# A change to a kernel

A Trainium2 kernel in Tile for eight cores. Each change is traced through the code before it is run; then its result is given, and at the end why.

## The inputs

From the reference program:

~~~python
D_MODEL = 2048
BATCH = 1
SEQ = 256
DEPTH = 2
N_MIXERS = 2
N_POOL_LAYERS = (DEPTH + 1) // 2
N_ATTN_LAYERS = DEPTH // 2
POOL_WINDOWS = (2, 4, 8, 16)
N_POOL_GROUPS = len(POOL_WINDOWS)
POOL_GROUP = D_MODEL // N_POOL_GROUPS
DIFF_HEAD_DIM = 128
N_DIFF_HEADS = D_MODEL // (2 * DIFF_HEAD_DIM)
V_HEAD_DIM = 2 * DIFF_HEAD_DIM
Q_BLOCK = 128
D_FF = int(math.ceil((8 * D_MODEL / 3) / 256) * 256)
RMS_EPS = 1e-6
kernel_name = "hybrid_pool_diffattn_alibi_swiglu"
_drawn_inputs = setup_float32
def setup_float32(seed: int = 0) -> dict:
    key = jax.random.key(0)
    ks = jax.random.split(key, 20)
    f32 = jnp.float32
    D = D_MODEL
    def nrm(k, shape, fan_in):
        return jax.random.normal(k, shape, f32) * (fan_in ** -0.5)
    def gain(k, shape):
        return 1.0 + 0.02 * jax.random.normal(k, shape, f32)
    return {
        "x": jax.random.normal(ks[0], (BATCH, SEQ, D), f32),
        "norm_mix": gain(ks[1], (DEPTH, D)),
        "norm_ffn": gain(ks[2], (DEPTH, D)),
        "pool_w": nrm(ks[3], (N_POOL_LAYERS, N_POOL_GROUPS, POOL_GROUP, POOL_GROUP), POOL_GROUP),
        "pool_scale": gain(ks[4], (N_POOL_LAYERS, D)),
        "w_qkv": nrm(ks[5], (N_ATTN_LAYERS, D, 3 * D), D),
        "lambda_q1": 0.1 * jax.random.normal(ks[6], (N_ATTN_LAYERS, DIFF_HEAD_DIM), f32),
        "lambda_k1": 0.1 * jax.random.normal(ks[7], (N_ATTN_LAYERS, DIFF_HEAD_DIM), f32),
        "lambda_q2": 0.1 * jax.random.normal(ks[8], (N_ATTN_LAYERS, DIFF_HEAD_DIM), f32),
        "lambda_k2": 0.1 * jax.random.normal(ks[9], (N_ATTN_LAYERS, DIFF_HEAD_DIM), f32),
        "subln_g": gain(ks[10], (N_ATTN_LAYERS, V_HEAD_DIM)),
        "w_o": nrm(ks[11], (N_ATTN_LAYERS, D, D), D),
        "w_gate": nrm(ks[12], (DEPTH, D, D_FF), D),
        "w_up": nrm(ks[13], (DEPTH, D, D_FF), D),
        "w_down": nrm(ks[14], (DEPTH, D_FF, D), D_FF),
        "final_norm": gain(ks[15], (D,)),
    }
def setup_float32(seed=0):
    import zlib
    import numpy as np
    out = dict(_drawn_inputs(seed))
    spreads = {}
    factors = {'norm_ffn': 3.201,
     'pool_scale': 3.328,
     'lambda_k2': 2.774,
     'subln_g': 6.351,
     'final_norm': 2.749}
    for name, (base, spread) in spreads.items():
        noise = np.random.default_rng([zlib.crc32(name.encode()), seed]).standard_normal(out[name].shape)
        drawn = base * np.exp(spread * noise) if base else spread * noise
        out[name] = __import__('jax').numpy.asarray(drawn.astype(out[name].dtype))
    for name, factor in factors.items():
        out[name] = (out[name] * factor).astype(out[name].dtype)
    return out
def setup_inputs():
    return {k: jnp.asarray(v).astype(jnp.bfloat16) for k, v in setup_float32(0).items()}
~~~

## The kernel

This version passes the check below.

~~~python
import math
from contextlib import ExitStack
import ml_dtypes
import numpy as np
import concourse.bass as bass
from concourse import mybir
BF = mybir.dt.bfloat16
F32 = mybir.dt.float32
ALU = mybir.AluOpType
ACTF = mybir.ActivationFunctionType
AX = mybir.AxisListType
ET = mybir.EngineType
D = 2048
S = 256
DFF = 5632
FS = DFF // 8
NK = D // 128
EPS = 1e-6
WINDOWS = (2, 4, 8, 16)
LAMBDA_INIT = 0.8 - 0.6 * math.exp(-0.3 * 1)
NEG = -1.0e30
def input_shard_spec():
    ax = ("core_a", "core_b", "hbm")
    pair = ("core_a", "core_b")
    return {
        "x": (None, None, pair),
        "norm_mix": (None, pair),
        "norm_ffn": (None, ax),
        "pool_w": (None, pair, None, "hbm"),
        "pool_scale": (None, ax),
        "w_o": (None, None, ax),
        "w_gate": (None, None, ax),
        "w_up": (None, None, ax),
        "w_down": (None, None, ax),
        "final_norm": (ax,),
    }
def _tables():
    bf = ml_dtypes.bfloat16
    pool = np.zeros((8, 128, 2, S), np.float32)
    for c in range(8):
        w = WINDOWS[c // 2]
        a = np.zeros((S, S), np.float32)
        for t in range(S):
            lo = max(0, t - w + 1)
            a[t, lo : t + 1] = 1.0 / min(t + 1, w)
        a -= np.eye(S, dtype=np.float32)
        pool[c] = a.T.reshape(2, 128, S).transpose(1, 0, 2)
    bias = np.zeros((8, 2, 2, S), np.float32)
    for c in range(8):
        sl = 2.0 ** (-(c + 1))
        pos = np.arange(S, dtype=np.float32)
        bias[c, 0, 0] = -sl * pos
        bias[c, 1, 0] = 1.0
        bias[c, 0, 1] = 1.0
        bias[c, 1, 1] = sl * pos
    cst = np.zeros((128, 256), np.float32)
    cst[:, :128] = np.eye(128)
    cst[:, 128:] = np.where(np.arange(128)[None, :] > np.arange(128)[:, None], NEG, 0.0)
    return pool.astype(bf), bias.astype(bf), cst.astype(bf)
UP = (5, 0, 1, 2, 3, 4)
DOWN = (0, 1, 2, 5, 3, 4)
def kernel(tc, ins, outs):
    nc = tc.nc
    pool_np, bias_np, cst_np = _tables()
    pool_tab = nc.inline_tensor(pool_np, name="pool_tab")
    bias_tab = nc.inline_tensor(bias_np, name="bias_tab")
    cst_tab = nc.inline_tensor(cst_np, name="cst_tab")
    x = ins["x"]
    out = outs[0]
    groups = [list(range(8))]
    pid = nc.sync.partition_id()
    pid_pe = nc.tensor.partition_id()
    pid_dve = nc.vector.partition_id()
    with (
        tc.sbuf_pool(name="wp", bufs=1) as wp,
        tc.sbuf_pool(name="ap", bufs=1) as apool,
        tc.sbuf_pool(name="tp", bufs=2) as tp,
        tc.psum_pool(name="pp", bufs=8) as pp,
        tc.manual_schedule(),
        ExitStack() as stack,
    ):
        def bank(dtype=F32):
            return pp.tile([128, 512 if dtype == F32 else 1024], dtype, tag="bank", name="bank")
        def at(shape, dtype, name, tag=None):
            return apool.tile(shape, dtype, name=name, tag=tag or name)
        def bfv(ap):
            return ap.bitcast(BF)
        xt = at([128, 2, 512], BF, "xt")
        xg = [xt[:, b, :] for b in range(2)]
        pw = at([128, 4, 256], BF, "pw")
        pt = at([128, 2, S], BF, "pt")
        cst = at([128, 256], BF, "cst")
        v0 = at([4, 128], BF, "v0")
        v1 = at([6, 128], BF, "v1")
        v2 = at([8, 128], BF, "v2")
        fg = at([1, 256], BF, "fg")
        brow = at([128, 2, S], BF, "brow")
        nc.scalar.dma_start(out=cst[:], in_=cst_tab[:, :])
        nc.sync.dma_start(out=xt[:], in_=x[0, :, :].rearrange("(b p) f -> p b f", p=128))
        nc.sync.dma_start(out=v0[:], in_=ins["norm_mix"][0, :].rearrange("(a p) -> a p", p=128))
        nc.sync.dma_start(out=pw[:], in_=ins["pool_w"][0, 0, :, :].rearrange("(a p) f -> p a f", p=128))
        evA = [at([128, 8, 128], F32, f"evA{j}") for j in range(2)]
        evB = [at([128, 8, 128], F32, f"evB{j}") for j in range(2)]
        evO = [at([128, 8, 128], F32, f"evO{b}") for b in range(2)]
        evs = [at([128, 8, 2], F32, f"evs{i}") for i in range(6)]
        ag = [at([128, 8, 128], F32, f"ag{i}") for i in range(6)]
        cc = stack.enter_context(
            tc.collective(
                replica_groups=groups, shared_outs=[t[:] for t in (*evA, *evB, *evO, *evs, *ag)], sems=31
            )
        )
        sems = list(cc.sems)
        nc.gpsimd.dma_start(out=v1[0:4, :], in_=ins["norm_ffn"].rearrange("l (a p) -> (l a) p", p=128))
        nc.gpsimd.dma_start(out=v1[4:6, :], in_=ins["pool_scale"][0, :].rearrange("(a p) -> a p", p=128))
        def gather(dst, src):
            s = sems.pop(0)
            inc = cc.remote_dma_broadcast_einops(dst, src, remote_sem=s, repeat="R p f -> S p R f")
            cc.wait_inc(s, inc, acquire=[dst])
        ident = cst[:, 0:128]
        cmask = cst[:, 128:256]
        wsrc = at([128, 512], BF, "wsrc")
        nc.vector.memset(wsrc[:], 0.0)
        dummy = at([128, 1], F32, "dummy")
        nc.vector.memset(dummy[:], 1.0)
        nc.scalar.activation(dummy[:], dummy[:], ACTF.Abs_reciprocal_sqrt)
        ones32 = at([128, 128], F32, "ones32")
        nc.vector.memset(ones32[:], 1.0)
        nc.vector.memset(brow[:], 0.0)
        epsc = at([128, 1], F32, "epsc")
        nc.vector.memset(epsc[:], EPS)
        onesb = at([128, 128], BF, "onesb")
        nc.vector.memset(onesb[:], 1.0)
        mhalf = at([128, 2], F32, "mhalf")
        nc.vector.memset(mhalf[:], -0.5)
        a5 = [at([128, 128], BF, f"a5_{b}") for b in range(2)]
        for b in range(2):
            nc.vector.memset(a5[b][:], 0.0)
        tail_off = nc.vector.snap((pid_dve % 2) * 64)
        ident32 = at([128, 128], F32, "ident32")
        def warm(n):
            pk = bank()
            for _ in range(n):
                nc.tensor.matmul(pk[:], wsrc[:, 0:128], wsrc[:], start=True, stop=True)
        warm(6)
        WINDOW = 5
        stream = []
        pending = []
        def sync_on(d, earlier, reason):
            tc.add_manual_dep(
                d.ins,
                earlier.ins.name,
                mybir.DependencyInfo(mybir.DependencyClass.Sync, mybir.DependencyReason.DATA),
                reason=reason,
            )
        def pump(n=None, after=None, window=WINDOW):
            for _ in range(len(pending) if n is None else n):
                d = pending.pop(0)()
                if after is not None:
                    sync_on(d, after, "weight loads leave room for an exchange")
                    after = None
                if len(stream) >= window:
                    sync_on(d, stream[-window], "bounded number of weight loads in flight")
                stream.append(d)
        def wload(get):
            def go():
                o, i = get()
                return nc.sync.dma_start(out=o, in_=i)
            pending.append(go)
        gu = [{}, {}]
        def plan_gu(l):
            for j in range(2):
                for r0 in range(0, 8, 2):
                    for i in range(2):
                        for h, nm in enumerate(("w_gate", "w_up")):
                            def get(j=j, r0=r0, i=i, h=h, nm=nm):
                                if i == 0 and h == 0:
                                    t = wp.tile([128, 2, 2, FS], BF, tag=f"gu_{j}_{r0}", name=f"gu{l}_{j}_{r0}")
                                    gu[l][(r0, j)] = t[:, 0, :, :]
                                    gu[l][(r0 + 1, j)] = t[:, 1, :, :]
                                src = ins[nm][l, :, :].rearrange("(r j p) f -> j p r f", j=2, p=128)
                                return gu[l][(r0 + i, j)][:, h, :], src[j, :, r0 + i, :]
                            wload(get)
        wd = [{}, {}]
        def plan_wd(l):
            w = ins["w_down"][l, :, :]
            for i in DOWN:
                for h in range(2):
                    def get(i=i, h=h):
                        if h == 0:
                            wd[l][i] = wp.tile([128, 8 if i < 5 else 4, 256], BF, tag=f"wd{i}", name=f"wd{l}_{i}")
                        t = wd[l][i]
                        if i < 5:
                            src = w.rearrange("(r f) c -> f r c", r=8)
                            return t[:, h * 4 : h * 4 + 4, :], src[i * 128 : i * 128 + 128, h * 4 : h * 4 + 4, :]
                        src = w.rearrange("(c two f) d -> two f c d", two=2, f=FS)
                        return t[h * 64 : h * 64 + 64, :, :], src[h, 640:704, :, :]
                    wload(get)
        wq = {}
        def plan_wq():
            for j in range(2):
                for r0 in range(0, 8, 2):
                    for h in range(3):
                        def get(j=j, r0=r0, h=h):
                            if h == 0:
                                t = wp.tile([128, 2, 3, 256], BF, name=f"wq_{j}_{r0}")
                                wq[r0, j, 0] = t
                                wq[(r0, j)] = t[:, 0, :, :]
                                wq[(r0 + 1, j)] = t[:, 1, :, :]
                            t = wq[r0, j, 0]
                            src = ins["w_qkv"][0, :, :].rearrange("(r j p) f -> j p r f", j=2, p=128)
                            return t[:, :, h, :], src[j, :, r0 : r0 + 2, bass.ds(pid * 256 + h * D, 256)]
                        wload(get)
        wo = {}
        def plan_wo():
            for q in range(4):
                def get(q=q):
                    if q == 0:
                        wo[0] = wp.tile([128, 8, 2, 256], BF, name="wo")
                    src = ins["w_o"][0, :, :].rearrange("(r e p) c -> p r e c", r=8, e=2)
                    return wo[0][:, 2 * q : 2 * q + 2, :, :], src[:, 2 * q : 2 * q + 2, :, :]
                wload(get)
        plan_gu(0)
        plan_wd(0)
        plan_wq()
        plan_wo()
        plan_gu(1)
        plan_wd(1)
        pump(3)
        nc.sync.dma_start(out=pt[:], in_=pool_tab[bass.ds(pid, 1), :, :, :].rearrange("o p b t -> p (o b) t"))
        pump(7)
        def rsqrt_mean(dst, ssq, n, name):
            tmp = tp.tile([128, 2], F32, tag="rs_tmp", name=name)
            w = ssq.shape[-1]
            nc.vector.tensor_scalar(tmp[:, :w], ssq, 1.0 / n, EPS, op0=ALU.mult, op1=ALU.add)
            nc.gpsimd.tensor_tensor(dst, tmp[:, :w], mhalf[:, :w], ALU.pow)
        obase = nc.tensor.snap((pid_pe % 2) * 256)
        pays = tp.tile([128, 2], F32, tag="pays", name="pays")
        j1 = tp.tile([128, 512], BF, tag="sq1", name="j1")
        nc.vector.scalar_tensor_tensor(
            j1[:], xg[0], 1.0, xg[0], ALU.mult, ALU.mult, accum_out=pays[:, 0:1]
        )
        j2 = tp.tile([128, 512], BF, tag="sq2", name="j2")
        nc.scalar.activation(j2[:], xg[1], ACTF.Square, accum_out=pays[:, 1:2])
        gather(evs[5][:], pays[:])
        xgT = at([128, 4, S], BF, "xgT")
        xoT = at([128, 2, S], F32, "xoT")
        hTg = at([128, 2, S], F32, "hTg")
        hT = at([128, 2, S], F32, "hT")
        gm = at([128, 4], F32, "gm")
        gv = at([128, 6], F32, "gv")
        sg0 = at([128, 2], F32, "sg0")
        g_ffn0, g_ffn1, p_scale = gv[:, 0:2], gv[:, 2:4], gv[:, 4:6]
        pxg = [bank(BF), bank(BF)]
        pv0 = bank(BF)
        pxo = bank(BF)
        pz = [bank(), bank()]
        pv = bank(BF)
        for b in range(2):
            for ct in range(4):
                nc.tensor.transpose(
                    pxg[b][:, ct * 128 : ct * 128 + 128], xg[b][:, ct * 128 : ct * 128 + 128], ident
                )
        nc.tensor.transpose(pv0[:, 0:4], v0[:], ident[:4, :4])
        for b in range(2):
            for oc in range(2):
                nc.tensor.transpose(
                    pxo[:, oc * 256 + b * 128 : oc * 256 + b * 128 + 128],
                    xg[b][:, bass.ds(obase + oc * 128, 128)],
                    ident,
                )
        warm(1)
        nc.vector.tensor_copy(gm[:], pv0[:, 0:4])
        for b in range(2):
            nc.vector.tensor_tensor(
                xgT[:, :, b * 128 : b * 128 + 128],
                pxg[b][:, 0:512].rearrange("p (c t) -> p c t", c=4),
                gm[:].unsqueeze(2).to_broadcast([128, 4, 128]),
                ALU.mult,
            )
        ssx = at([128, 2], F32, "ssx")
        rx = at([128, 2], F32, "rx")
        nc.vector.tensor_reduce(ssx[:], evs[5][:].rearrange("p r b -> p b r"), AX.X, ALU.add)
        nc.scalar.activation(rx[:], ssx[:], ACTF.Abs_reciprocal_sqrt, bias=epsc[:], scale=0.5 / D)
        zr = at([128, 2, 256], BF, "zr")
        for b in range(2):
            for ct in range(4):
                nc.tensor.matmul(
                    pz[b][:, 0:256],
                    xgT[:, ct, b * 128 : b * 128 + 128],
                    pw[:, ct, :],
                    start=(ct == 0),
                    stop=(ct == 3),
                )
            if b == 0:
                nc.tensor.transpose(pv[:, 0:6], v1[:], ident[:6, :6])
        nc.vector.tensor_copy(gv[:], pv[:, 0:6])
        nc.vector.tensor_tensor(sg0[:], p_scale, g_ffn0, ALU.mult)
        nc.scalar.activation(hTg[:, 0, :], pxo[:, 0:256], ACTF.Copy, scale=g_ffn0[:, 0:1])
        nc.vector.tensor_scalar(zr[:, 0, :], pz[0][:, 0:256], rx[:, 0:1], None, op0=ALU.mult)
        nc.scalar.activation(zr[:, 1, :], pz[1][:, 0:256], ACTF.Copy, scale=rx[:, 1:2])
        nc.scalar.activation(hTg[:, 1, :], pxo[:, 256:512], ACTF.Copy, scale=g_ffn0[:, 1:2])
        nc.scalar.copy(xoT[:].rearrange("p a t -> p (a t)"), pxo[:, 0:512])
        nc.scalar.activation(dummy[:], dummy[:], ACTF.Silu)
        py = [bank(), bank()]
        for oc in range(2):
            for kt in range(2):
                nc.tensor.matmul(
                    py[oc][:, 0:S], zr[:, kt, oc * 128 : oc * 128 + 128], pt[:, kt, :], start=(kt == 0), stop=(kt == 1)
                )
        def send_h(j, acc, g, ev):
            pay = tp.tile([128, 128], F32, tag=f"pay{j}", name=f"pay{j}")
            d = nc.vector.scalar_tensor_tensor(
                bfv(pay[:]), acc, g[:, j : j + 1], hTg[:, j, :], ALU.mult, ALU.add
            )
            gather(ev[j][:], pay[:])
            return d
        sent = [send_h(oc, py[oc][:, 0:S], sg0, evA) for oc in range(2)]
        pump(6, after=sent[0])
        nc.sync.dma_start(
            out=v2[6:8, :], in_=ins["norm_mix"][1, bass.ds((pid % 2) * 256, 256)].rearrange("(a p) -> a p", p=128)
        )
        nc.sync.dma_start(out=brow[0:2, :, :], in_=bias_tab[bass.ds(pid, 1), :, :, :].rearrange("o a b t -> a (o b) t"))
        pump(16 + 12)
        for oc in range(2):
            nc.vector.scalar_tensor_tensor(
                hT[:, oc, :], py[oc][:, 0:S], p_scale[:, oc : oc + 1], xoT[:, oc, :], ALU.mult, ALU.add
            )
        nc.gpsimd.dma_start(out=v2[0:2, :], in_=ins["subln_g"][0, :].rearrange("(a p) -> a p", p=128))
        for i, n in enumerate(("lambda_q1", "lambda_k1", "lambda_q2", "lambda_k2")):
            nc.gpsimd.dma_start(out=v2[2 + i : 3 + i, :], in_=ins[n][0:1, :])
        nc.gpsimd.dma_start(out=fg[:], in_=ins["final_norm"].rearrange("(o f) -> o f", o=1))
        def squares():
            sqt = tp.tile([128, 2, S], BF, tag="sqt", name="sqt")
            for j in range(2):
                nc.scalar.activation(sqt[:, j, :], hT[:, j, :], ACTF.Square)
            return sqt
        def send_ssq(sqt, dst):
            ps = bank()
            for b in range(2):
                for j in range(2):
                    nc.tensor.matmul(
                        ps[:, b : b + 1],
                        sqt[:, j, b * 128 : b * 128 + 128],
                        onesb[:, 0:1],
                        start=(j == 0),
                        stop=(j == 1),
                    )
            pays = tp.tile([128, 2], F32, tag="pays", name="pays")
            nc.vector.tensor_copy(pays[:], ps[:, 0:2])
            gather(dst[:], pays[:])
        def token_scales(es, name):
            ss = tp.tile([128, 2], F32, tag="ss", name=name + "ss")
            nc.vector.tensor_reduce(ss[:], es[:].rearrange("p r b -> p b r"), AX.X, ALU.add)
            rc = at([128, 2], F32, name + "rc")
            rsqrt_mean(rc[:], ss[:], D, name + "t")
            dg = tp.tile([128, 2, 128], F32, tag="dg", name=name + "dg")
            for b in range(2):
                nc.vector.tensor_scalar(dg[:, b, :], ident32[:], rc[:, b : b + 1], None, op0=ALU.mult)
            return rc, dg
        def rbc_matmul(dg):
            pb = bank()
            for b in range(2):
                nc.tensor.matmul(pb[:, b * 128 : b * 128 + 128], ones32[:], dg[:, b, :], start=True, stop=True)
            return pb
        def residual_gain(g):
            for j in range(2):
                nc.vector.tensor_scalar(hTg[:, j, :], hT[:, j, :], g[:, j : j + 1], None, op0=ALU.mult)
        agt = at([128, 4, S], BF, "agt")
        def ffn_up(l, ev, es, sqt, mid, pre):
            banks = {i: bank() for i in UP}
            w = gu[l]
            def mm(i, kt, first, last):
                h = bfv(ev[kt[1]][:, kt[0], :])
                if i == 5:
                    for b in range(2):
                        nc.tensor.matmul(
                            banks[5][:, b * 128 : b * 128 + 128],
                            h[:, b * 128 : b * 128 + 128],
                            w[kt][:, :, 640:704],
                            start=(first and b == 0),
                            stop=(last and b == 1),
                        )
                else:
                    f = i * 128
                    nc.tensor.matmul(banks[i][:, 0:256], w[kt][:, 0, f : f + 128], h, start=first, stop=False)
                    nc.tensor.matmul(banks[i][:, 256:512], w[kt][:, 1, f : f + 128], h, start=False, stop=last)
            for r in range(8):
                for i in UP:
                    mm(i, (r, 0), r == 0, False)
                if r == 1:
                    send_ssq(sqt, es)
                if r == 5:
                    mid()
            rc, dg = token_scales(es, f"f{l}")
            rb = at([128, S], F32, "rb")
            for r in range(pre):
                for i in UP:
                    mm(i, (r, 1), False, False)
            for n, i in enumerate(UP):
                for r in range(pre, 8):
                    mm(i, (r, 1), False, r == 7)
                if n == 0:
                    pb = rbc_matmul(dg)
                    for b in range(2):
                        sg = tp.tile([128, 64], BF, tag="sgt", name="sgt")
                        nc.scalar.activation(
                            sg[:], banks[5][:, b * 128 : b * 128 + 64], ACTF.Silu, scale=rc[:, b : b + 1]
                        )
                        nc.vector.scalar_tensor_tensor(
                            a5[b][:, bass.ds(tail_off, 64)],
                            banks[5][:, b * 128 + 64 : b * 128 + 128],
                            rc[:, b : b + 1],
                            sg[:],
                            ALU.mult,
                            ALU.mult,
                        )
                    nc.scalar.copy(rb[:], pb[:, 0:S])
                    continue
                if n == 2:
                    p5 = bank(BF)
                    for b in range(2):
                        nc.tensor.transpose(p5[:, b * 128 : b * 128 + 128], a5[b][:], ident)
                    pay5 = tp.tile([128, 128], F32, tag="pay5", name="pay5")
                    nc.vector.tensor_copy(bfv(pay5[:]), p5[:, 0:S])
                    gather(ag[5][:], pay5[:])
                t = tp.tile([128, 2, S], BF, tag="gu", name="gu")
                nc.vector.tensor_tensor(
                    t[:],
                    banks[i][:].rearrange("p (a t) -> p a t", a=2),
                    rb[:].unsqueeze(1).to_broadcast([128, 2, S]),
                    ALU.mult,
                )
                sg = tp.tile([128, S], BF, tag="sg", name="sg")
                nc.scalar.activation(sg[:], t[:, 0, :], ACTF.Silu)
                paya = tp.tile([128, 128], F32, tag=f"paya{i}", name="paya")
                made = nc.vector.tensor_tensor(bfv(paya[:]), sg[:], t[:, 1, :], ALU.mult)
                gather(ag[i][:], paya[:])
            a = bfv(ag[5][:, :, :]).rearrange("p (c two) t -> p two c t", two=2)
            nc.vector.tensor_tensor(agt[:], a[:, 0, :, :], a[:, 1, :, :], ALU.add)
            return made
        DK = [
            (i, r) for i in DOWN for r in range(8 if i < 5 else 4)
        ]
        def a_k(k):
            return agt[:, k[1], :] if k[0] == 5 else bfv(ag[k[0]][:, k[1], :])
        def finish(j, acc, g, ev):
            d = send_h(j, acc, g, ev)
            nc.vector.tensor_tensor(hT[:, j, :], hT[:, j, :], acc, ALU.add)
            return d
        def attend(aT, vt, b):
            po = bank()
            for eh in range(2):
                for kb in range(b + 1):
                    nc.tensor.matmul(
                        po[:, eh * 128 : eh * 128 + 128],
                        vt[:, kb, eh * 128 : eh * 128 + 128],
                        aT[:, kb * 128 : kb * 128 + 128],
                        start=(kb == 0),
                        stop=(kb == b),
                    )
            return po
        def head_norm(b, po, sq, gs):
            pss = bank()
            for eh in range(2):
                nc.tensor.matmul(
                    pss[:, 0:128], onesb[:], sq[:, eh * 128 : eh * 128 + 128], start=(eh == 0), stop=(eh == 1)
                )
            ro = tp.tile([128, 128], F32, tag="ro", name="ro")
            nc.scalar.activation(ro[:], pss[:, 0:128], ACTF.Abs_reciprocal_sqrt, bias=epsc[:], scale=1.0 / 256)
            payo = tp.tile([128, 128], F32, tag="payo", name="payo")
            for eh in range(2):
                d = nc.vector.scalar_tensor_tensor(
                    bfv(payo[:, eh * 64 : eh * 64 + 64]),
                    po[:, eh * 128 : eh * 128 + 128],
                    gs[:, eh : eh + 1],
                    ro[:],
                    ALU.mult,
                    ALU.mult,
                )
            gather(evO[b][:], payo[:])
            return d
        sqt = squares()
        nc.vector.tensor_copy(ident32[:], ident)
        lam = {}
        def mid0():
            pv2 = bank(BF)
            nc.tensor.transpose(pv2[:, 0:8], v2[:], ident[:8, :8])
            gv2 = at([128, 8], F32, "gv2")
            nc.vector.tensor_copy(gv2[:], pv2[:, 0:8])
            gs = at([128, 2], F32, "gs")
            nc.vector.tensor_scalar(gs[:], gv2[:, 0:2], 1.0 - LAMBDA_INIT, None, op0=ALU.mult)
            lp = at([128, 2], F32, "lp")
            nc.vector.tensor_tensor(lp[:], gv2[:, 2:6:2], gv2[:, 3:7:2], ALU.mult)
            lam.update(g_mix1=gv2[:, 6:8], gs=gs, lp=lp)
            residual_gain(lam["g_mix1"])
        made = ffn_up(0, evA, evs[0], sqt, mid0, 3)
        pump(24 + 4, after=made)
        pl = bank()
        nc.tensor.matmul(pl[:, 0:2], ones32[:], lam["lp"][:], start=True, stop=True)
        le = at([128, 2], F32, "le")
        nc.scalar.activation(le[:], pl[:, 0:2], ACTF.Exp)
        nlam = at([128, 1], F32, "nlam")
        nc.vector.tensor_tensor(nlam[:], le[:, 1:2], le[:, 0:1], ALU.subtract)
        nc.vector.tensor_scalar(nlam[:], nlam[:], -LAMBDA_INIT, None, op0=ALU.add)
        gs = lam["gs"]
        accs = [bank(), bank()]
        def down0(j, pieces):
            for k in DK:
                if k[0] in pieces:
                    nc.tensor.matmul(
                        accs[j][:, 0:S],
                        wd[0][k[0]][:, k[1], j * 128 : j * 128 + 128],
                        a_k(k),
                        start=(k == DK[0]),
                        stop=(k == DK[-1]),
                    )
        down0(0, DOWN[:4])
        down0(1, DOWN[:2])
        down0(0, DOWN[4:])
        finish(0, accs[0][:, 0:S], lam["g_mix1"], evB)
        down0(1, DOWN[2:])
        finish(1, accs[1][:, 0:S], lam["g_mix1"], evB)
        residual_gain(g_ffn1)
        sqt = squares()
        pump(22)
        qb = [bank(), bank(), bank()]
        def qk_mm(c, kt, first, last):
            h = bfv(evB[kt[1]][:, kt[0], :])
            nc.tensor.matmul(qb[c][:, 0:256], wq[kt][:, 0, c * 128 : c * 128 + 128], h, start=first, stop=False)
            nc.tensor.matmul(qb[c][:, 256:512], wq[kt][:, 1, c * 128 : c * 128 + 128], h, start=False, stop=last)
        def v_mm(kt, first, last):
            h = bfv(evB[kt[1]][:, kt[0], :])
            for b in range(2):
                nc.tensor.matmul(
                    qb[2][:, b * 256 : b * 256 + 256],
                    h[:, b * 128 : b * 128 + 128],
                    wq[kt][:, 2, :],
                    start=(first and b == 0),
                    stop=(last and b == 1),
                )
        for r in range(8):
            qk_mm(0, (r, 0), r == 0, False)
            qk_mm(1, (r, 0), r == 0, False)
            v_mm((r, 0), r == 0, False)
            if r == 2:
                send_ssq(sqt, evs[1])
        rcq, dgq = token_scales(evs[1], "q")
        qk = at([128, 2, 2, S], BF, "qk", tag="xgT")
        rbq = at([128, 2, S], F32, "rbq", tag="xoT")
        for c in range(2):
            for r in range(8):
                qk_mm(c, (r, 1), False, r == 7)
            if c == 0:
                pb = rbc_matmul(dgq)
                nc.scalar.activation(rbq[:, 0, :], pb[:, 0:S], ACTF.Copy, scale=128.0**-0.5)
                nc.vector.tensor_copy(rbq[:, 1, :], pb[:, 0:S])
            nc.vector.tensor_tensor(qk[:, c, :, :], qb[c][:].rearrange("p (a t) -> p a t", a=2), rbq[:], ALU.mult)
        for r in range(8):
            v_mm((r, 1), False, r == 7)
        vt = at([128, 2, 256], BF, "vt")
        nc.vector.tensor_scalar(vt[:, 0, :], qb[2][:, 0:256], rcq[:, 0:1], None, op0=ALU.mult)
        nc.scalar.activation(vt[:, 1, :], qb[2][:, 256:512], ACTF.Copy, scale=rcq[:, 1:2])
        sb = [bank(), bank()]
        for b in range(2):
            n = 128 * (b + 1)
            for c in range(2):
                dst = sb[b][:, c * 256 : c * 256 + n]
                qs = slice(b * 128, b * 128 + 128)
                nc.tensor.matmul(dst, qk[:, c, 0, qs], qk[:, c, 1, 0:n], start=(c == 0), stop=False)
                nc.tensor.matmul(dst, brow[:, 0, qs], brow[:, 1, 0:n], start=False, stop=False)
                nc.tensor.matmul(sb[b][:, c * 256 + n - 128 : c * 256 + n], ident, cmask, start=False, stop=(c == 1))
        probs = []
        for b in range(2):
            n = 128 * (b + 1)
            sv = sb[b][:].rearrange("p (c k) -> p c k", c=2)[:, :, 0:n]
            nm = tp.tile([128, 2], F32, tag="nm", name="nm")
            nc.vector.tensor_reduce(nm[:], sv, AX.X, ALU.max, negate=True)
            e = tp.tile([128, 2, S], BF, tag="e", name="e")
            rs = tp.tile([128, 2], F32, tag="rs", name="rs")
            for c in range(2):
                nc.scalar.activation(
                    e[:, c, 0:n], sv[:, c, :], ACTF.Exp, bias=nm[:, c : c + 1], accum_out=rs[:, c : c + 1]
                )
            probs.append((e, rs))
        nc.scalar.activation(dummy[:], dummy[:], ACTF.Abs_reciprocal_sqrt)
        pa = [bank(BF), bank(BF)]
        aT = [tp.tile([128, S], BF, tag="aT", name="aT") for _ in range(2)]
        def mix_probs(b):
            n = 128 * (b + 1)
            e, rs = probs[b]
            ri = tp.tile([128, 2], F32, tag="ri", name="ri")
            nc.vector.reciprocal(ri[:], rs[:])
            rl = tp.tile([128, 1], F32, tag="rl", name="rl")
            nc.vector.tensor_tensor(rl[:], ri[:, 1:2], nlam[:], ALU.mult)
            t = tp.tile([128, S], BF, tag="et", name="et")
            nc.vector.tensor_scalar(t[:, 0:n], e[:, 1, 0:n], rl[:], None, op0=ALU.mult)
            a = tp.tile([128, S], BF, tag="a", name="a")
            nc.vector.scalar_tensor_tensor(a[:, 0:n], e[:, 0, 0:n], ri[:, 0:1], t[:, 0:n], ALU.mult, ALU.add)
            for kb in range(b + 1):
                nc.tensor.transpose(pa[b][:, kb * 128 : kb * 128 + 128], a[:, kb * 128 : kb * 128 + 128], ident)
        sq = [tp.tile([128, 256], BF, tag="jo", name="jo") for _ in range(2)]
        mix_probs(0)
        nc.vector.tensor_copy(aT[0][:, 0:128], pa[0][:, 0:128])
        pos = [attend(aT[0], vt, 0)]
        mix_probs(1)
        nc.scalar.activation(sq[0][:], pos[0][:, 0:256], ACTF.Square)
        nc.vector.tensor_copy(aT[1][:], pa[1][:, 0:256])
        pos.append(attend(aT[1], vt, 1))
        head_norm(0, pos[0], sq[0], gs)
        nc.scalar.activation(sq[1][:], pos[1][:, 0:256], ACTF.Square)
        head_norm(1, pos[1], sq[1], gs)
        nc.scalar.activation(dummy[:], dummy[:], ACTF.Silu)
        warm(5)
        po = [bank(), bank()]
        for b in range(2):
            ob = bfv(evO[b][:, :, :]).rearrange("p r (e t) -> p r e t", e=2)
            for j in range(2):
                for k in range(16):
                    nc.tensor.matmul(
                        po[j][:, b * 128 : b * 128 + 128],
                        wo[0][:, k // 2, k % 2, j * 128 : j * 128 + 128],
                        ob[:, k // 2, k % 2, :],
                        start=(k == 0),
                        stop=(k == 15),
                    )
                if b == 1:
                    sent = finish(j, po[j][:, 0:S], g_ffn1, evA)
        warm(6)
        pump(after=sent)
        sqt = squares()
        gf = at([128, 256], F32, "gf")
        hR = at([128, 2, 256], F32, "hR")
        fg32 = at([1, 256], F32, "fg32")
        def mid1():
            nc.vector.tensor_copy(fg32[:], fg[:])
            pf = bank()
            nc.tensor.matmul(pf[:, 0:256], ones32[0:1, :], fg32[:], start=True, stop=True)
            nc.scalar.copy(gf[:], pf[:, 0:256])
            for b in range(2):
                ph = bank()
                for oc in range(2):
                    nc.tensor.transpose(
                        ph[:, oc * 128 : oc * 128 + 128], hT[:, oc, b * 128 : b * 128 + 128], ident32[:]
                    )
                nc.scalar.copy(hR[:, b, :], ph[:, 0:256])
        ffn_up(1, evA, evs[2], sqt, mid1, 0)
        nc.scalar.activation(dummy[:], dummy[:], ACTF.Abs_reciprocal_sqrt)
        for b in range(2):
            evf = evB[b][:].rearrange("p r f -> p (r f)").rearrange("p (c r f) -> p c r f", c=2, r=8)
            pss = tp.tile([128, 2], F32, tag="pays", name="pss")
            halves = 1 if b == 0 else 2
            w = 256 // halves
            for c in range(halves):
                cs = slice(c * w, c * w + w)
                acc = bank()
                for n, k in enumerate(DK):
                    nc.tensor.matmul(
                        acc[:, 0:w],
                        a_k(k)[:, b * 128 : b * 128 + 128],
                        wd[1][k[0]][:, k[1], cs],
                        start=(n == 0),
                        stop=(n == len(DK) - 1),
                    )
                h4 = tp.tile([128, 256], F32, tag="h4", name="h4")
                nc.vector.tensor_tensor(h4[:, 0:w], hR[:, b, cs], acc[:, 0:w], ALU.add)
                jq = tp.tile([128, 256], BF, tag="jq", name="jq")
                nc.scalar.activation(jq[:, 0:w], h4[:, 0:w], ACTF.Square, accum_out=pss[:, c : c + 1])
                payf = tp.tile([128, 128], F32, tag="payf", name="payf")
                nc.vector.tensor_tensor(bfv(payf[:, 0 : w // 2]), h4[:, 0:w], gf[:, cs], ALU.mult)
                if halves == 1:
                    nc.vector.memset(pss[:, 1:2], 0.0)
                    gather(evB[b][:], payf[:])
                else:
                    gather(evf[:, c, :, :], payf[:, 0:64])
            gather(evs[3 + b][:], pss[:])
            ss = tp.tile([128, 1], F32, tag="ssf", name="ssf")
            nc.vector.tensor_reduce(ss[:], evs[3 + b][:], AX.XY, ALU.add)
            rf = tp.tile([128, 1], F32, tag="rf", name="rf")
            nc.scalar.activation(rf[:], ss[:], ACTF.Abs_reciprocal_sqrt, bias=epsc[:], scale=1.0 / D)
            if halves == 1:
                src = bfv(evB[b][:, :, :]).rearrange("p r (c f) -> p r c f", c=2)
            else:
                src = bfv(evB[b][:].rearrange("p r f -> p (r f)")).rearrange("p (c r f) -> p r c f", c=2, r=8)
            ot = bfv(evA[b][:, :, :])
            dst = ot.rearrange("p r (c f) -> p r c f", c=2)
            for lo, hi in ((0, 3), (3, 6), (6, 8)):
                if lo < 6:
                    nc.vector.tensor_scalar(dst[:, lo:hi], src[:, lo:hi], rf[:], None, op0=ALU.mult)
                else:
                    nc.scalar.activation(dst[:, lo:hi], src[:, lo:hi], ACTF.Copy, scale=rf[:])
                (nc.sync if lo < 6 else nc.scalar).dma_start(
                    out=out[0, b * 128 : b * 128 + 128, lo * 256 : hi * 256],
                    in_=ot[:, lo:hi, :].rearrange("p r f -> p (r f)"),
                )
~~~

## The check

Each version is built for the chip and then run in the instruction-level simulator with its race detector on. The run must end, and the outputs must be finite and agree with the reference within bounds. A version can fail by a data race, a semaphore race, a deadlock, NaN or inf, wrong values, a read of memory that it has not written, or a refusal by the build. The simulator fills memory that was never written with NaN and refuses most reads of bytes that still belong to an earlier tile. Tile gives a tile its slot at its first write; tiles of one tag take their slots in the order in which the code first writes them, while other ready work may be reordered; a deadlock over slots is found when the kernel is built.

## Change 1, to the kernel above

~~~diff
--- before.py
+++ after.py
@@ -227,7 +227,7 @@
         plan_wd(1)
         pump(3)
         nc.sync.dma_start(out=pt[:], in_=pool_tab[bass.ds(pid, 1), :, :, :].rearrange("o p b t -> p (o b) t"))
-        pump(7)
+        pump(5)
         def rsqrt_mean(dst, ssq, n, name):
             tmp = tp.tile([128, 2], F32, tag="rs_tmp", name=name)
             w = ssq.shape[-1]
@@ -281,6 +281,9 @@
         rx = at([128, 2], F32, "rx")
         nc.vector.tensor_reduce(ssx[:], evs[5][:].rearrange("p r b -> p b r"), AX.X, ALU.add)
         nc.scalar.activation(rx[:], ssx[:], ACTF.Abs_reciprocal_sqrt, bias=epsc[:], scale=0.5 / D)
+        nc.vector.tensor_copy(gv[:], pv[:, 0:6])
+        nc.vector.tensor_tensor(sg0[:], p_scale, g_ffn0, ALU.mult)
+        nc.scalar.activation(hTg[:, 0, :], pxo[:, 0:256], ACTF.Copy, scale=g_ffn0[:, 0:1])
         zr = at([128, 2, 256], BF, "zr")
         for b in range(2):
             for ct in range(4):
@@ -293,9 +296,6 @@
                 )
             if b == 0:
                 nc.tensor.transpose(pv[:, 0:6], v1[:], ident[:6, :6])
-        nc.vector.tensor_copy(gv[:], pv[:, 0:6])
-        nc.vector.tensor_tensor(sg0[:], p_scale, g_ffn0, ALU.mult)
-        nc.scalar.activation(hTg[:, 0, :], pxo[:, 0:256], ACTF.Copy, scale=g_ffn0[:, 0:1])
         nc.vector.tensor_scalar(zr[:, 0, :], pz[0][:, 0:256], rx[:, 0:1], None, op0=ALU.mult)
         nc.scalar.activation(zr[:, 1, :], pz[1][:, 0:256], ACTF.Copy, scale=rx[:, 1:2])
         nc.scalar.activation(hTg[:, 1, :], pxo[:, 256:512], ACTF.Copy, scale=g_ffn0[:, 1:2])
@@ -315,7 +315,7 @@
             gather(ev[j][:], pay[:])
             return d
         sent = [send_h(oc, py[oc][:, 0:S], sg0, evA) for oc in range(2)]
-        pump(6, after=sent[0])
+        pump(8, after=sent[0])
         nc.sync.dma_start(
             out=v2[6:8, :], in_=ins["norm_mix"][1, bass.ds((pid % 2) * 256, 256)].rearrange("(a p) -> a p", p=128)
         )
~~~

### Trace

1. The diff, hunk by hunk.
 - `pump(7)` becomes `pump(5)` after the `pt` load: two fewer weight loads early, on the sync queue, `gu_*` tags.
 - Three lines move up, ahead of the `zr` loop: `tensor_copy(gv[:], pv[:, 0:6])`, the `sg0` product, and the `hTg[:, 0, :]` activation. They touch the PSUM tile `pv` (tag `bank`), `gv`, `sg0`, `pxo`, `hTg`.
 - The same three lines leave their place after the loop.
 - `pump(6, after=sent[0])` becomes `pump(8, after=sent[0])`.

2. Load counts. `plan_gu(0)` queues 2·4·2·2 = 32 loads, `plan_wd(0)` 12, `plan_wq` 24, `plan_wo` 4, `plan_gu(1)` 32, `plan_wd(1)` 12, 116 in all. Before: 3+7+6+28 = 44, which is all of gu(0) and wd(0). After: 3+5+8+28 = 44. Totals agree, so every later `pump` takes the same loads.

3. Does a group of four loads split badly? A `gu` tile is created at the load with `i == 0 and h == 0`. Loads 0-2 come from `pump(3)`, 3-7 from `pump(5)`, 8-15 from `pump(8)`. Each closure runs in list order, so `gu[l][(r0, j)]` exists before its other three loads. The window dependency uses `stream[-5]`, which exists once five loads are streamed; load 8 gets the extra dependency on `sent[0]`, as load 10 did before. Does `sent[0]` depend on any load from 8 on? It reads `py[0]`, `sg0`, `hTg`; those derive from `xt`, `pw`, `pt`, `v1`, none of them in `stream`. No cycle from the pumps.

4. Who writes `pv` before the moved read? `pv = bank(BF)` only names the tile. A search of its uses gives one writer: `nc.tensor.transpose(pv[:, 0:6], v1[:], ident[:6, :6])`, inside the `zr` loop under `if b == 0`. That line now stands after `nc.vector.tensor_copy(gv[:], pv[:, 0:6])`. In program order the copy reads a tile that nothing has yet written.

5. Could dependency tracking turn this around? Tile's dependencies come from access history in the order the code is traced: the copy sees no earlier write of `pv`, and the later transpose becomes a write after a read. The copy therefore does not wait for the transpose; the transpose waits for the copy. `tc.manual_schedule()` stands in the `with`, which gives no ground for moving the copy behind its writer either.

6. What does the copy meet? A tile gets its slot at its first write, and tag `bank` has eight slots. In first-write order: `warm(6)` takes one, then `pxg[0]`, `pxg[1]`, `pv0`, `pxo`, the `warm(1)` bank, giving six. At the moved copy `pz[0]`, `pz[1]` and `pv` have had no write. So `pv` has no slot when the read of it is traced. Either the read is refused as a read of an unwritten tile, or the tile is given a slot by the read.

7. Does the slot question give a deadlock instead? If the read waited for a slot given by the transpose, and the transpose waited for the read (write after read), the two would wait on each other. This needs the read to be treated as a waiter on allocation; the printed lines do not decide how the builder treats a read before the first write. A read with no earlier writer has no producer to wait on, so the plainer consequence is an unwritten read.

8. If the read ran on a bank anyway, what bytes? A never-written PSUM bank holds NaN in the simulator, and a bank left by an earlier tile is refused. Then `gv` would feed `sg0` and `hTg` with NaN, and NaN would reach `evA` through `send_h`. The refusal of the read comes earlier than any such value.

9. The other two moved lines. `sg0` reads `p_scale` and `g_ffn0`, slices of `gv` written by the copy just before, so the order within the three holds. The `hTg[:, 0, :]` activation reads `pxo[:, 0:256]`, written by the `oc == 0` transposes above; that read closes. `ACTF.Copy` with a `[128, 1]` scale from SBUF is legal, and a VectorE read of a bf16 PSUM tile is allowed, as the Trainium skill's PSUM page states for any dtype. Only `pv` lacks its writer.

10. Weighing. The pump regrouping balances at 44 and closes. The read of `pv` before its only writer holds on every schedule and on every core. The forecast is a failure by reading memory never written; a slot deadlock at build is the second possibility, NaN the third.

Verdict before the run: it reads memory that it has not written, or goes out of bounds (chance of passing: 2 in 100).

### Result

The version read memory that it had not written, or went out of bounds.

~~~text
concourse.bass_interp.WorkerFailure: Worker process crashed during simulation: 1 (exit code 1), 2 (exit code 1), 8 (exit code 1)
Worker 1 raised RuntimeError: Attempt to read data for psum tensor bank_207 (id: 8) accessed memory that's uninitialized
(The other workers' errors are in this exception's `raised`, and on stderr.)
~~~

## Trying a fix

Step 4 found it: `psum tensor bank_207` fits `pv`, likely, since every tile made by `bank()` has the name `bank`, and the "uninitialized" read is the `gv` copy. A repair must supply the transpose of `v1` before that copy; moving the transpose keeps the early gains.

~~~diff
--- before.py
+++ after.py
@@ -282,4 +282,5 @@
         nc.vector.tensor_reduce(ssx[:], evs[5][:].rearrange("p r b -> p b r"), AX.X, ALU.add)
         nc.scalar.activation(rx[:], ssx[:], ACTF.Abs_reciprocal_sqrt, bias=epsc[:], scale=0.5 / D)
+        nc.tensor.transpose(pv[:, 0:6], v1[:], ident[:6, :6])
         nc.vector.tensor_copy(gv[:], pv[:, 0:6])
         nc.vector.tensor_tensor(sg0[:], p_scale, g_ffn0, ALU.mult)
@@ -295,6 +296,4 @@
                     stop=(ct == 3),
                 )
-            if b == 0:
-                nc.tensor.transpose(pv[:, 0:6], v1[:], ident[:6, :6])
         nc.vector.tensor_scalar(zr[:, 0, :], pz[0][:, 0:256], rx[:, 0:1], None, op0=ALU.mult)
         nc.scalar.activation(zr[:, 1, :], pz[1][:, 0:256], ACTF.Copy, scale=rx[:, 1:2])
~~~

The copy into `gv` now follows the only writer of `pv`. First writes of tag `bank` become `pv` seventh, `pz[0]` eighth, `pz[1]` ninth; the ninth reuses the `warm(6)` bank, as before. The transpose waits only for `v1` and `cst`, whose loads wait for nothing later. The pump total stays 44. A hidden fault in the regrouped loads remains a small risk. Chance of passing: 95 in 100.

The patched version passed the check.

The run confirms the cause for the simulator; the patched version was not run on a chip. The patch cures the fault and keeps the early `gv`, `sg0` and `hTg` lines and the regrouped pumps. It gives up the place of the transpose behind the `pz[0]` matmuls: in TensorE's queue those now stand behind its wait for `v1`. Beside the `pv0` transpose would be another place.

## Why change 1 failed

Tile builds its dependencies from the access history in code order: a read waits for writes that stand before it, and a write that stands after it is only ordered behind the read. Before the change the copy into `gv` stood below the `zr` loop, so it waited for the transpose inside it.

A chip would be harmed too (not run): the Trainium skill's PSUM page says PSUM keeps what earlier matmuls or kernels left. `gv` would hold stale values, or zeros in a fresh process, in place of the `norm_ffn` and `pool_scale` gains, and they would enter `sg0`, `hTg`, `hT` and the payloads sent into `evA`.

The trace in hindsight. The forecast was right, and by the right cause. Step 4 decided it. The load counts of step 2 hold: 32, 12, 24, 4, 32 and 12 make 116, and 3+7+6+28 and 3+5+8+28 are both 44; the patched version passed with the regrouped pumps in it.

Step 3's list of what `sent[0]` derives from is incomplete: it leaves out `v0`, `cst` and the gathered `evs[5]`; none of these is in `stream` either, so its conclusion stands. Steps 6 and 7 left open, as a guess about the builder, whether a slot deadlock would come first; the result settles that the build went through and the read was refused in the simulator. Step 8's placing of the refusal ahead of any NaN is borne out.

To carry over. When a change moves a read of a tile, in PSUM or SBUF, upward, or a write of it downward, find the instruction that writes the value read, inside loops and under conditions too, and check that it still stands earlier in the code than the read; Tile adds no wait for a write that comes later.
